# A change to a kernel

A Trainium2 kernel in raw Bass. Each change is traced through the code before it is run; then its result is given, and at the end why.

## The inputs

From the reference program:

~~~python
D_MODEL = 1024
BATCH = 1
SEQ = 256
DEPTH = 1
GRID_W = 64
CTX_LEN = 256
CHUNK = 64
GLA_HEADS = 4
GLA_DK = 64
GLA_DV = 128
GLA_GATE_RANK = 16
GLA_GATE_TAU = 16.0
RET_HEADS = 4
RET_DK = 128
RET_DV = 128
RET_GAMMA_EXP0 = 5
ROPE_BASE = 10000.0
N_EXPERTS = 16
EC_CAPACITY_FACTOR = 2
EXPERT_FF = 1408
N_ADA = 6
EPS = 1e-6
GLA_QK = GLA_HEADS * GLA_DK
GLA_V = GLA_HEADS * GLA_DV
RET_QK = RET_HEADS * RET_DK
RET_V = RET_HEADS * RET_DV
MIX_WIDTH = GLA_V + RET_V
IN_WIDTHS = (GLA_QK, GLA_QK, GLA_V, 2 * GLA_GATE_RANK, GLA_V, RET_QK, RET_QK, RET_V, RET_V)
IN_WIDTH = sum(IN_WIDTHS)
IN_SPLIT_POINTS = tuple(int(p) for p in np.cumsum(IN_WIDTHS)[:-1])
F32 = jnp.float32
DEPTH_2 = 2
D_MIX = D_MODEL
N_MIXERS = 4
GROUP_W = D_MIX // N_MIXERS
N_PARTS = 10
D_IN = N_PARTS * GROUP_W
CONV_A_K = 31
DIFF_HEADS = 4
DIFF_DQK = GROUP_W // (2 * DIFF_HEADS)
DIFF_DV = 2 * DIFF_DQK
ROPE_HALF = DIFF_DQK // 2
Q_BLOCK = 128
CHUNK_2 = 128
SG_GROUPS = 4
CONV_D_K = 3
def setup_inputs(seed=0):
    out = dict(first_inputs(seed))
    for name, value in second_inputs(seed + 1).items():
        if name != "x":
            out[name + "_2"] = value
    return out
def setup_inputs(seed=0):
    import zlib
    import numpy as np
    out = dict(_drawn_inputs(seed))
    spreads = {}
    factors = {'norm1_w': 4.676,
     'gla_gate_b': 5.121,
     'gla_norm_w': 8.0,
     'ret_norm_w': 7.799,
     'norm2_w': 5.976,
     'conv_a_b_2': 8.0,
     'ln_a_g_2': 7.263,
     'ln_a_b_2': 64.0,
     'lam_q1_2': 4.025,
     'lam_k1_2': 5.82,
     'lam_q2_2': 8.0,
     'lam_k2_2': 8.0,
     'subln_g_2': 7.027,
     'sg_ln_g_2': 7.622,
     'sg_ln_b_2': 64.0,
     'sg_b_2': 7.55,
     'norm2_g_2': 3.54}
    for name, (base, spread) in spreads.items():
        noise = np.random.default_rng([zlib.crc32(name.encode()), seed]).standard_normal(out[name].shape)
        drawn = base * np.exp(spread * noise) if base else spread * noise
        out[name] = jnp.asarray(drawn.astype(out[name].dtype))
    for name, factor in factors.items():
        out[name] = (out[name] * factor).astype(out[name].dtype)
    return out
~~~

## The kernel

This version passes the check below. Parts that the changes do not touch are left out, as marked.

~~~python
from contextlib import ExitStack
import numpy as np
import concourse.bass as bass
from concourse import mybir
F32 = mybir.dt.float32
F32R = mybir.dt.float32r
ACT = mybir.ActivationFunctionType
ALU = mybir.AluOpType
AX = mybir.AxisListType
P = 128
T = 256
N2 = 2 * T
D = 1024
KT = D // P
EPS = 1e-6
# ... lines 16 to 25 left out
DQ = 32
# ... lines 27 to 93 left out
def build(nc, ap, out):
    with ExitStack() as ctx:
        TOTAL = 53003
        big = ctx.enter_context(nc.sbuf_tensor("big", [P, TOTAL], F32))
        PB = [ctx.enter_context(nc.psum_tensor(f"bank{i}", [P, 512], F32))[:, :] for i in range(8)]
        BIG_AT = nc.sbuf_base - 4 * TOTAL
        sems = {}
        def S(name):
            if name not in sems:
                sems[name] = ctx.enter_context(nc.semaphore(name))
            return sems[name]
# ... lines 105 to 125 left out
        resid = pers_view("resid", KT, N2)
        h = pers_view("h", KT, N2)
        wr = pers_view("wr", KT, E)
        csil_all = pers_view("csil", 2 * KT * 32 + 10)
# ... lines 130 to 135 left out
        rs = pers_view("rs", N2)
        rm = pers_view("rm", 16)
        w_sq, eps_t = rm[:, 0:8], rm[:, 8:9]
# ... lines 139 to 145 left out
        def v0(name, *dims):
            return view(PERS + names2["v0"][0] + V0_AT[name][0], *dims)
# ... lines 148 to 153 left out
        ident, ones, sel2 = c0("ident", P), c0("ones", P), c0("sel2", 4, 2)
# ... lines 155 to 319 left out
        NWB, WU = 4, KT * P
# ... lines 321 to 361 left out
        def unit1(t, u):
            return t[u % NWB].rearrange("p (k n) -> p k n", k=4)
        def w_unit(n):
# ... lines 365 to 367 left out
            return slot(MLP_SLOT[2 + c], 4, D)[:, :, q * 256:(q + 1) * 256]
        def w_split(t, n, k=KT):
            return t[n % NWB].rearrange("p (k n) -> p k n", k=k)
# ... lines 371 to 394 left out
            def link(ins):
                n[0] += 1
                ins.then_inc(S(name), 1)
                eng.wait_ge(S(name), n[0])
            return link
        def bc(a, axis, shape):
            return a.unsqueeze(axis).to_broadcast(shape)
        def proj1_pairs():
# ... lines 403 to 405 left out
            def tm(dst, p):
                return [(P, 512, 2 * x, 0, "D", dst[:, 2 * x:2 * x + 2, p * 256:(p + 1) * 256], None)
# ... lines 408 to 440 left out
        def proj2_tiles(layer):
# ... lines 442 to 444 left out
            out = [[fm(256, m, "A", tg[:, m, 0:nf], "sigmoid") for m in range(2)]
                   + [fm(0, m, "D", glu[:, m, 0:nf // T, 15:15 + T], ("times", tg[:, m, 0:nf], m)) for m in range(2)],
                   [fm(0, m, "A", tc[:, m, 0:nf], None) for m in range(2)]
                   + [fm(256, m, "D", cx[:, m, 0:nf // T, 1:1 + T], ("times", tc[:, m, 0:nf], m)) for m in range(2)],
                   [fm(0, m, "A", qf[:, m, 0:nf], None) for m in range(2)]
                   + [fm(256, m, "A", kf[:, m, 0:nk], None, nk) for m in range(2)],
                   [(P, nk, True, 0, None, "A", vt[:, m * nk // T:(m + 1) * nk // T, :], None) for m in range(2)]
                   + [fm(256, m, "A", uf[:, m, 0:nf], "gelu") for m in range(2)],
                   [(P, nf, True, 0, None, "A", sv[:, m * nf // T:(m + 1) * nf // T, :], "gelu") for m in range(2)]
# ... lines 454 to 464 stand in the diff
            PROJ2_AT.append(at)
            at += sum(len(g) for g in proj2_tiles(l_))
            OUT2_AT.append(at)
# ... lines 468 to 478 left out
        def n_d(groups):
            return sum(t[5] == "D" for g in groups for t in g)
# ... lines 481 to 511 left out
        def _(sp):
# ... lines 513 to 521 left out
            sp.dma_start(big[:, PERS + names2["v0"][0]:PERS + names2["v0"][0] + V0_N], ap["v0"]).then_inc(S("first_in"), 16)
            sp.dma_start(resid[:, :, 0:T], ap["xT"]).then_inc(S("tokens_in"), 16)
            sp.dma_start(resid[:, :, T:N2], ap["ctxT"]).then_inc(S("tokens_in"), 16)
# ... lines 525 to 590 left out
            def ada2_load(n):
                b = ADA2_BUF[n]
                if n == 5:
                    sp.wait_ge(S("ss"), SS_AT[3] + 1)
# ... lines 595 to 599 left out
            for layer in range(2):
# ... lines 601 to 620 left out
                if layer:
                    sp.wait_ge(S("ss"), SS_AT[5] + 1)
# ... lines 623 to 638 left out
            for q in range(4):
                sp.wait_ge(S("final"), 2 * q + 2)
                sp.dma_start(out[:, 2 * q:2 * q + 2, :], resid[:, 2 * q:2 * q + 2, 0:T]).then_inc(S("stored"), 16)
            sp.wait_ge(S("stored"), 64)
        @block.gpsimd
        def _(pool):
# ... lines 645 to 658 left out
            pool.dma_start(resid[:, :, T:N2], ap["ctx2T"]).then_inc(S("second_in"), 16)
# ... lines 660 to 673 left out
            for v in range(28 + 64):
# ... lines 675 to 678 left out
                elif v < 28:
# ... lines 680 to 685 left out
        def _(pe):
# ... lines 687 to 691 left out
            def mm(o, l, r, start=True, stop=True):
                return nc.tensor.matmul(o, l, r, start=start, stop=stop)
# ... lines 694 to 730 left out
            def ada_step(*chunks):
                ada_columns()
                for i in chunks:
# ... lines 734 to 743 stand in the diff
                    for tt in range(2):
                        for x, t in enumerate(order):
                            m = mm(PB[SS_BANK[k]][:, 2 * tt:2 * tt + 2], sq[:, t, tt * P:(tt + 1) * P], ones[:, 0:2], x == 0, x == 1)
                    m.then_inc(S("ss"), 1)
                    return
                for x, t in enumerate(order):
                    if k == 0:
# ... lines 751 to 760 stand in the diff
                        pe.wait_ge(S("sq_a"), SQ_AT[k] + KT)
                    m = mm(PB[SS_BANK[k]][:, 0:n], ones, sq[:, t, 0:n], x == 0, x == len(order) - 1)
                m.then_inc(S("ss"), 1)
            def spread_rstd(k):
                pe.wait_ge(S("rstd"), COMPACT[k])
# ... lines 766 to 771 stand in the diff
            def bank_free(n):
                if n >= 4:
                    s, v = tiles.emptied(n - 4)
                    pe.wait_ge(s, v)
# ... lines 776 to 788 left out
            norm_sums(0, N2)
# ... lines 790 to 818 left out
            for p, pair in enumerate(proj1_pairs()):
                pe.wait_ge(S("w_lo_ready"), 2 * p + 2 + LEAD)
                for x, (_, N, tt, col, owner, _, _) in enumerate(pair):
# ... lines 822 to 825 left out
                    if tt == "turned":
                        pe.wait_ge(*tiles.emptied(len(proj1_pairs()[0])))
                        for y in range(2):
                            m = nc.tensor.transpose(PB[t % 4][:, y * P:(y + 1) * P], gktm[:, y, col * P:(col + 1) * P], ident)
# ... lines 830 to 854 left out
                if p == 1:
                    q = tiles.add("D")
# ... lines 857 to 1026 left out
                tiles.add("D")
# ... lines 1028 to 1032 left out
                bank_free(tiles.add("D"))
# ... lines 1034 to 1042 left out
            pe.wait_ge(S("tile_out_D"), tiles.owner.count("D"))
# ... lines 1044 to 1102 left out
            def expert_step(i, q):
# ... lines 1104 to 1137 left out
                if q == 5:
                    pe.wait_ge(S("gs_out"), i + 1)
                    mm(PB[4], ident[0:E, i:i + 1].to_broadcast([E, P]), pa).then_inc(S("bc_ps"), 1)
# ... lines 1141 to 1145 left out
            def c_norm_sum():
                for k in range(KT):
                    m = mm(PB[3][:, 0:T], ones, c_mix[:, k, :], k == 0, k == KT - 1)
                m.then_inc(S("ss"), 1)
# ... lines 1150 to 1285 left out
            pe.wait_ge(S("selg_ready"), E)
            scatter(E - 1, 0)
            scatter(E - 1, 1)
            keep_busy(10, 7)
# ... lines 1290 to 1296 stand in the diff
                    keep_busy(4, 5)
                def layer_norm_sums(r):
                    if r == 0:
# ... lines 1300 to 1358 left out
                    if n % 12 and n % 4 == 0:
                        ada_cols(n // 4 - 1)
                    ada_rows(n)
# ... lines 1362 to 1367 stand in the diff
                        pe.wait_ge(S("tile_out_A"), A_TILES_BEFORE[layer] + n_a(proj2_tiles(layer)[:3]))
                        mm(PB[4], c2("rot2", P), qf[:, :, 0:T]).then_inc(S("rope2_ps"), 1)
                        mm(PB[5], c2("rot2", P), kf[:, :, 0:T]).then_inc(S("rope2_ps"), 1)
                    for x, (_, n, tok_major, _, _, owner, _, _) in enumerate(group):
# ... lines 1372 to 1376 left out
                        elif j > 1:
                            unit_product(j, n, tok_major, owner)
                ada_step(ADA2_GAP[layer][0])
                for x in ("A", "D"):
# ... lines 1381 to 1432 left out
                ts = units_begin(20, 4, "D")
# ... lines 1434 to 1450 left out
                for q in range(4, KT):
                    unit_product(20 + q, nf, False, "D")
                pe.wait_ge(*tiles.emptied(OUT2_AT[layer] + 5))
                def context_sums():
# ... lines 1455 to 1457 left out
                    m.then_inc(S("ss"), 1)
                b = dve_split(layer, 28)
                hb = KT + 24 * layer + 2 * KT
                def mlp_pe(i, paired):
# ... lines 1462 to 1482 left out
                    if layer == 0 and paired:
                        pe.wait_ge(S("rms"), 7)
# ... lines 1485 to 1504 left out
        def _(act):
# ... lines 1506 to 1508 left out
            def ada_out(*chunks):
                for i in chunks:
# ... lines 1511 to 1516 left out
                    A(part[:, b % 3, :], PB[ada_bank(i)], ACT.Copy).then_inc(S("ada_part"), 1)
            def norm_sqrt(k, n):
                A(rm[:, 9:10], eps_t, ACT.Sqrt)
                act.wait_ge(S("ss"), SS_AT[k] + 1)
# ... lines 1521 to 1524 left out
                A(rs[:, 0:n], sums, ACT.Sqrt, bias=eps_t, scale=1.0 / D).then_inc(S("rms"), 1)
            def norm_shift(k):
                a = NORMS[k][0]
                layer, _, row = NORM_SETS[a]
                for t in range(KT):
                    act.wait_ge(S("hn"), t + 1)
                    A(h[:, t, 0:T], h[:, t, 0:T], ACT.Identity, bias=modv[:, layer, row - 8 + t, 0:1]).then_inc(S("h_a"), 1)
# ... lines 1532 to 1536 left out
            A(lg[:, 1, :], v0("rdl", 8), ACT.Abs).then_inc(S("exp_log"), 1)
# ... lines 1538 to 1547 left out
            for t in range(4):
                A(h[:, t, :], resid[:, t, :], ACT.Square).then_inc(S("sq_a"), 1)
# ... lines 1550 to 1552 left out
            def w1_high(u):
                if u % 4 == 0:
                    act.wait_ge(S(f"slot_full{u // 4 % 2}"), 16 * (u // 4 % 2 + u // 8 + 1))
                if u >= NWB:
                    act.wait_ge(S("tile_in"), PAIR_END[(u - NWB) // 2])
                A(unit1(w1_hi, u), unit1_raw(u), ACT.Copy).then_inc(S("w_hi_ready"), 1)
# ... lines 1559 to 1576 left out
            for p, pair in enumerate(proj1_pairs()):
                if p == 2:
                    n += 1
                if p == 4:
                    for tt in range(4):
                        act.wait_ge(S("gate_ps"), tt + 1)
                        A(la[:, tt, :], PB[(6, 4)[tt % 2]], ACT.Copy).then_inc(S("gate_out"), 1)
# ... lines 1584 to 1603 left out
                if p == 0:
                    act.wait_ge(S("gate_in"), 32)
                    A(wgz_hi, wgz, ACT.Copy).then_inc(S("wgz_split"), 1)
# ... lines 1607 to 1613 left out
                if p == 6:
                    A(lt, lt, ACT.Ln, bias=1.0).then_inc(S("exp_log"), 1)
                    A(lg[:, 1, :], lg[:, 1, :], ACT.Ln, bias=1.0).then_inc(S("exp_log"), 1)
            act.wait_ge(S("tile_in"), PROJ1_END[-1])
            for n in range(4):
                act.wait_ge(S("decay_ps"), n + 1)
                dst = kw[:, n, :] if n < 2 else ke[:, n - 2, :]
                A(dst, PB[4 + n], ACT.Exp, scale=1 / GATE_TAU).then_inc(S("decay_out"), 1)
            act.wait_ge(S("la_lg_wk"), 2)
            def decays(hh):
                if hh >= 2:
                    act.wait_ge(S("dec_ready"), hh - 1)
                for d in range(2):
                    i_ = A(dec_t[:, hh % 2, d * 512:(d + 1) * 512], c1("rel", 2, 512)[:, d, :], ACT.Exp,
                           scale=lg[:, 0, d * 4 + hh:d * 4 + hh + 1])
# ... lines 1629 to 1638 left out
            A(em, em, ACT.Exp, scale=-1 / GATE_TAU).then_inc(S("decay_out"), 1)
# ... lines 1640 to 1646 left out
            for hp2 in range(2):
                act.wait_ge(S("mixer_ps"), hp2 + 4)
                A(og[:, hp2:GH:2, :], PB[4 + hp2][:, :].rearrange("p (a b) -> p a b", a=2), ACT.Copy).then_inc(S("j_out"), 1)
            for hh in range(RH):
                for d in range(2):
                    i_ = A(rqd[:, hh, d * T:(d + 1) * T], c1("qpos", 2, T)[:, d, :], ACT.Exp,
                           scale=lg[:, 0, d * 4 + hh:d * 4 + hh + 1])
# ... lines 1654 to 1660 left out
            A(rs[:, 0:8], rs[:, 0:8], ACT.Sqrt).then_inc(S("hn_rms"), 1)
            ada_out(20)
            for hh in range(RH):
                act.wait_ge(S("or_ps"), hh + 1)
                A(orr[:, hh, :], PB[6 + hh % 2][:, 0:T], ACT.Copy).then_inc(S("or_out"), 1)
            act.wait_ge(S("hn_step"), 5)
            A(rs[:, 8:16], rs[:, 8:16], ACT.Sqrt).then_inc(S("hn_rms"), 1)
            ada_out(21)
            for mt in range(KT):
                act.wait_ge(S("tile_out_D"), n_d(proj1_tiles()) + 1 + mt + 1)
                A(h[:, mt, 0:T], resid[:, mt, 0:T], ACT.Square).then_inc(S("sq_a"), 1)
# ... lines 1672 to 1676 left out
            for n in range(4):
# ... lines 1678 to 1680 left out
                A(htm_full[:, n % 2, n // 2, :], src, ACT.Copy).then_inc(S("htm_out"), 1)
# ... lines 1682 to 1686 left out
            def gathered(k):
                act.wait_ge(S("xeT_ps"), KT + k + 1)
                A(xeT[:, k, NEAR:E * CAP], PB[k % 4][:, NEAR:E * CAP], ACT.Copy).then_inc(S("xeT_out"), 1)
            C_FUNC = {"gate": ACT.Sigmoid, "u": ACT.Gelu_apprx_tanh, "sv": ACT.Gelu_apprx_tanh}
            C_INTO = {"gate": c_tg, "q": c_q, "k": kf[:, :, T:N2], "cg": c_tc, "u": c_u, "bg": c_bg}
            def expert_step(i, q):
# ... lines 1693 to 1697 left out
                if q == 5:
# ... lines 1699 to 1701 left out
                    A(bcs, PB[4], ACT.Copy).then_inc(S("bcs_out"), 1)
# ... lines 1703 to 1705 left out
                if q == 11:
# ... lines 1707 to 1709 left out
                    A(ye, PB[6][:, 0:256], ACT.Copy).then_inc(S("ye_out"), 1)
            def c_evict(n):
                _, kind, m_ = C_TILES[n]
                act.wait_ge(*c_tile_ready(n))
                bank, func = PB[C_BANK[n]], C_FUNC.get(kind, ACT.Copy)
# ... lines 1715 to 1720 left out
            def c_exps(u):
                act.wait_ge(S("amax"), u + 1)
                for comp in range(2):
                    c_ = 2 * (u % 2) + comp
                    i_ = A(c_E[:, u % 2, comp, :], PB[comp][:, 0:T], ACT.Exp, bias=c_s4[:, 16 + c_:17 + c_],
                           scale=float(DQ) ** -0.5, accum_out=c_s4[:, 20 + c_:21 + c_])
                i_.then_inc(S("exp_done"), 1)
            def c_weights_out(u):
# ... lines 1729 to 1731 left out
                A(c_WT, PB[2][:, 0:T], ACT.Copy).then_inc(S("wt_ready"), 1)
            def ctx_step(step):
                for x, base in enumerate((C_SQ1, C_SQ2)):
                    if step == base:
# ... lines 1736 to 1739 left out
                        A(c_mix[:, 0:4, :], c_x[:, 0:4, :], ACT.Square).then_inc(S("c_sq"), 1)
                    if step == base + 2:
                        act.wait_ge(S("ss"), x + 3)
                        A(c_rs[:, 0, :], PB[3][:, 0:T], ACT.Sqrt, bias=eps_t, scale=1.0 / D).then_inc(S("rms"), 1)
                    if step in (base + 3, base + 4):
                        for t in range(4 * (step - base - 3), 4 * (step - base - 2)):
                            act.wait_ge(S("c_hs"), KT * x + t + 1)
                            A(c_h[:, t, :], c_h[:, t, :], ACT.Identity,
                              bias=modv[:, 1, 24 * x + t, 1:2]).then_inc(S("c_h"), 1)
# ... lines 1749 to 1761 left out
                if step == C_LN - 2:
                    act.wait_ge(S("sv_var"), 1)
                    A(c_s4[:, 12:14], c_s4[:, 12:14], ACT.Sqrt).then_inc(S("sv_std"), 1)
                if step == C_LN + 1:
                    act.wait_ge(S("ln_var"), 1)
                    A(c_rs, c_rs, ACT.Sqrt).then_inc(S("ln_std"), 1)
                if step == C_LN + 2:
                    act.wait_ge(S("ln_out"), 1)
                    for m_ in range(2):
                        i_ = A(c_mix[:, m_, :], c_tg[:, m_, :], ACT.Silu, bias=v2(0, "lab", 2)[:, m_:m_ + 1],
                               scale=v2(0, "lag", 2)[:, m_:m_ + 1])
# ... lines 1773 to 1780 left out
                        A(c_h1[:, r % 2, u_, :], PB[n % 2][:, 0:T], ACT.Relu).then_inc(S("c_relu"), 1)
            for i in range(E):
                for q in range(12):
# ... lines 1784 to 1796 stand in the diff
                    s = j // 4 % 3 if j < 28 else MLP_SEM[0]
                    loads = mlp_loads[layer][s] - (7 - s + 2) // 3 + j // 12 if j < 28 else mlp_loads[layer][s]
                    act.wait_ge(S(f"slot_full{s}"), 16 * (loads + 1))
                if j >= NWB:
                    act.wait_ge(S("tile_in"), PROJ2_AT[layer] + unit_tiles(j - NWB))
                A(proj_split(w_hi, j), proj_unit(layer, j) if j < 28 else w_unit(j - 28), ACT.Copy) \
                    .then_inc(S("w_hi_ready"), 1)
            for layer in range(2):
                nf = T
                k0 = 3 + 2 * layer
                def ada2_out(n):
                    if n % 4 < 3:
                        return
                    act.wait_ge(S("ada2_used"), n + 1)
                    if n > 3:
                        act.wait_ge(S("ada2_cols"), n // 4)
                    A(part2[:, 0:256], PB[7][:, 0:256], ACT.Copy).then_inc(S("ada2_part"), 1)
                def h_high(tiles_):
                    for k in tiles_:
                        A(h_hi[k][:, 0:nf], h[:, k, 0:nf], ACT.Copy).then_inc(S("h_hi_ready"), 1)
# ... lines 1817 to 1831 stand in the diff
                        j = n - PROJ2_AT[layer]
                        if owner == "A":
                            act.wait_ge(S("tile_in"), n + 1)
# ... lines 1835 to 1837 left out
                            scale = float(DQ) ** -0.5 if j in (8, 9) else 1.0
                            total = s4[:, 8 + j - 16:9 + j - 16] if j in (16, 17) else None
                            A(dst, src, FUNC[func], scale=scale, accum_out=total).then_inc(S("tile_out_A"), 1)
                        if j < 18:
                            w_high(layer, j + NWB)
                        n += 1
                        if j == 17:
                            act.wait_ge(S("tile_out_A"), A_TILES_BEFORE[layer] + n_a(proj2_tiles(layer)) - 2)
                            link(A(s4[:, 10:12], s4[:, 8:10], ACT.Copy, scale=-1.0 / GW))
                            for m_ in range(2):
                                i_ = A(sv_dev[:, m_, :], sv[:, m_, :], ACT.Square, bias=s4[:, 10 + m_:11 + m_],
                                       accum_out=s4[:, 12 + m_:13 + m_])
                            link(i_)
                            A(s4[:, 12:14], s4[:, 12:14], ACT.Sqrt, bias=eps_t, scale=1.0 / GW).then_inc(S("sv_std"), 1)
                A(rm[:, 9:10], eps_t, ACT.Exp)
                w_high(layer, 18 + NWB)
                units = attn_units(layer)
                u0 = UNIT_AT[layer]
                def exps(u):
# ... lines 1857 to 1859 left out
                    for comp in range(2):
                        i_ = A(Eb[:, u % 2, comp, :], PB[2 * (u % 2) + comp], ACT.Exp,
                               bias=s4[:, 16 + 2 * (u % 2) + comp:17 + 2 * (u % 2) + comp],
# ... lines 1863 to 1866 left out
                for g in ADA2_GAP[layer]:
                    ada2_out(g)
                for u, (s_, qt, hh) in enumerate(units):
                    if u + 1 < len(units):
                        exps(u + 1)
                    if u == 0:
                        w_high(layer, 19 + NWB)
                    ada2_out(ADA2_UNIT[layer] + u)
                    if u == 7:
                        act.wait_ge(S("ln_var"), layer + 2)
                        A(rs[:, 0:nf], rs[:, 0:nf], ACT.Sqrt).then_inc(S("ln_std"), 1)
# ... lines 1878 to 1880 left out
                    A(weights_to(u), PB[4][:, :].rearrange("p (a b) -> p a b", a=2), ACT.Copy).then_inc(S("wt_ready"), 1)
# ... lines 1882 to 1885 left out
                A(tc, PB[6][:, :].rearrange("p (a b) -> p a b", a=2), ACT.Square).then_inc(S("osq_ready"), 1)
                for g in ADA2_TAIL[layer]:
                    ada2_out(g)
# ... lines 1889 to 1891 left out
                A(rs, PB[4], ACT.Sqrt, bias=eps_t, scale=1.0 / 64).then_inc(S("o_rms"), 1)
                act.wait_ge(S("ln_out"), layer + 2)
                for m_ in range(2):
                    i_ = A(mix[:, m_, 0:nf], acca[:, m_, 0:nf], ACT.Silu,
                           bias=v2(layer, "lab", 2)[:, m_:m_ + 1], scale=v2(layer, "lag", 2)[:, m_:m_ + 1])
# ... lines 1897 to 1901 left out
                for q in range(KT):
                    w_high(layer, 20 + q + NWB)
                    act.wait_ge(S("tile_out_D"), D_TILES_AFTER_OUT[layer] - KT + q + 1)
                    a_, row = NORM_SETS[3 + 2 * layer][0], NORM_SETS[3 + 2 * layer][2]
                    if q == 0:
                        A(r_hi[:, :, T:T + 2], modv[:, a_, row - 8:row, 0:1].to_broadcast([P, KT, 2]), ACT.Copy)
                    A(sq_out[:, q, 0:nf], resid[:, q, 0:nf], ACT.Square).then_inc(S("sq_a"), 1)
                    A(r_hi[:, q, 0:nf], resid[:, q, 0:nf], ACT.Copy, scale=asc[:, 3 + 2 * layer, q, 0:1]) \
                        .then_inc(S("h_hi_ready"), 1)
                    if layer == 0:
                        A(h[:, q, T:N2], resid[:, q, T:N2], ACT.Square).then_inc(S("cx_sq"), 1)
                norm_sqrt(k0 + 1, nf)
                if layer == 0:
                    act.wait_ge(S("ss"), 7)
                    A(rs[:, T:N2], PB[5][:, 0:T], ACT.Sqrt, bias=eps_t, scale=1.0 / D).then_inc(S("rms"), 1)
                def h1_high(i, n):
                    c, q = n // 4, n % 4
                    act.wait_ge(S("h1_sq"), 32 * layer + 8 * i + n + 1)
                    A(h1_hi[c][:, q, 0:nf], h1[:, c, q, 0:nf], ACT.Copy).then_inc(S("h1_hi_ready"), 1)
                def mlp_round(i, last, context=False):
                    for n in range(16):
# ... lines 1923 to 1926 left out
                        if n < 12 or not last:
# ... lines 1928 to 1931 left out
                            A(round_split(w_hi, m), w_unit(m), ACT.Copy).then_inc(S("w_hi_ready"), 1)
# ... lines 1933 to 1938 left out
                        if context and (i, n) in CONTEXT_AT:
                            k = CONTEXT_AT.index((i, n))
                            act.wait_ge(S("cx_scaled"), KT + k + 1)
                            A(h_hi[k][:, T:N2], h[:, k, T:N2], ACT.Identity, bias=modv[:, 2, k, 1:2]).then_inc(S("cx_hi"), 1)
                        if n >= 12 and last:
                            nx = T
                            for dt in (2 * q, 2 * q + 1):
                                act.wait_ge(S("y_out"), 64 * layer + 56 + dt + 1 + 4)
                                A(h[:, dt, 0:nx], resid[:, dt, 0:nx], ACT.Square).then_inc(S("sq_a"), 1)
# ... lines 1948 to 1959 left out
        def _(dve):
# ... lines 1961 to 1964 left out
            def tt(o, a, b, op):
                return V.tensor_tensor(o, a, b, op)
            def norm_apply(k, n, first=0, last_=KT):
                rstd = rstd_ps if k in COMPACT else rs
                a, w, _ = NORMS[k]
                if a is None:
                    for t in range(KT):
                        V.scalar_tensor_tensor(resid[:, t, 0:n], resid[:, t, 0:n],
                                               v0("norms", 8, KT)[:, w, t:t + 1], rstd[:, 0:n], ALU.mult, ALU.mult) \
                            .then_inc(S("final"), 1)
                    return None
                layer, _, row = NORM_SETS[a]
                if k not in SPLIT_NORM:
                    for t in range(KT):
                        i_ = V.scalar_tensor_tensor(h[:, t, 0:T], resid[:, t, 0:T], asc[:, a, t, 0:1], rstd[:, 0:T],
                                                    ALU.mult, ALU.mult)
                        i_.then_inc(S("hn"), 1)
                    return i_
                hh = h_hi if k else hh1
                for t in range(first, last_ + 1):
                    if t < last_:
                        for s_ in range(n // T):
                            c_ = slice(s_ * T, (s_ + 1) * T)
                            i_ = V.scalar_tensor_tensor(h[:, t, c_], resid[:, t, c_], asc[:, a, t, s_:s_ + 1],
                                                        rstd[:, c_], ALU.mult, ALU.mult)
                        i_.then_inc(S("h_scaled"), 1)
                    if t > first:
                        dve.wait_ge(S("h_hi_ready"), H_SPLIT_AT[k] + t)
                        for s_ in range(n // T):
                            c_ = slice(s_ * T, (s_ + 1) * T)
                            i_ = V.scalar_tensor_tensor(h_lo[t - 1][:, c_], h[:, t - 1, c_],
                                                        modv[:, layer, row - 9 + t, s_:s_ + 1],
                                                        hh[t - 1][:, c_].bitcast(F32), ALU.add, ALU.subtract)
                        i_.then_inc(S("h_split"), 1)
            def norm_rest(k, n):
                dve.wait_ge(S("rms"), SS_AT[k] + 1)
                if k in COMPACT:
                    V.reciprocal(rs[:, 0:2], rs[:, 0:2]).then_inc(S("rstd"), 1)
                    dve.wait_ge(S("rstd_ps"), COMPACT[k])
                else:
                    link(V.reciprocal(rs[:, 0:n], rs[:, 0:n]))
                return norm_apply(k, n)
            def add_square(k, t):
                sq = sq_out if ROLLED.get(k) == "out" else h
                dve.wait_ge(S("sq_a"), SQ_AT[k] + t + 1)
                dve.wait_ge(S("sq_d"), SQ_D_AT[k] + t - 1)
                tt(sq[:, 0, 0:T], sq[:, 0, 0:T], sq[:, t, 0:T], ALU.add).then_inc(S("sq_d"), 1)
            TAPS_AT = [0]
            d_out = [n_d(proj1_tiles()) + 1 + KT]
            V.memset(csil_all, 0.0).then_inc(S("set_up"), 1)
            V.memset(eps_t, EPS).then_inc(S("set_up"), 1)
            dve.wait_ge(S("tokens_in"), 32)
            for t in range(4, KT):
                tt(h[:, t, :], resid[:, t, :], resid[:, t, :], ALU.mult).then_inc(S("sq_d"), 1)
# ... lines 2019 to 2037 left out
            dve.wait_ge(S("rms"), 1)
# ... lines 2039 to 2187 left out
            def head_vars(g):
                x = slice(8 * g, 8 * g + 8)
                V.tensor_scalar(rs[:, x], PB[3][:, 128 + 16 * g:144 + 16 * g].rearrange("p (t x) -> p t x", x=2)[:, :, 0],
                                1.0 / P, EPS, ALU.mult, ALU.add).then_inc(S("hn_step"), 1)
            def head_roots(g):
                x = slice(8 * g, 8 * g + 8)
                dve.wait_ge(S("hn_rms"), g + 1)
                link(V.reciprocal(rs[:, x], rs[:, x]))
                tt(view(B1["la"][0] + 1024 * g, 8, P), bc(ident, 1, [P, 8, P]), bc(rs[:, x], 2, [P, 8, P]), ALU.mult) \
                    .then_inc(S("hn_step"), 1)
            def head_mix(g, banks):
                o_, w_, dst = ((og, "gnorm", mix_g), (orr, "rnorm", mix_r))[g]
                for hh in range(4):
                    i_ = V.scalar_tensor_tensor(dst[:, hh, :], o_[:, hh, :], v0(w_, 4)[:, hh:hh + 1],
# ... lines 2202 to 2235 left out
            for mt in range(KT):
                dve.wait_ge(S("tile_in"), n + 1)
                V.scalar_tensor_tensor(resid[:, mt, 0:T], out1_bank(mt), modv[:, 0, 16 + mt, 0:1], resid[:, mt, 0:T],
# ... lines 2239 to 2242 left out
            norm_rest(1, T)
# ... lines 2244 to 2251 left out
            link(V.reciprocal(sm[:, 4:6], sm[:, 2:4]))
# ... lines 2253 to 2270 left out
                            bc(pos[:, x, first:last], 2, [P, n, CAP]), bc(c0("iota32", CAP), 1, [P, n, CAP]), ALU.is_equal)
                i_.then_inc(S("routed"), 1)
            dve.wait_ge(S("router_ps"), 6)
# ... lines 2274 to 2279 stand in the diff
                dve.wait_ge(S("z_ps"), 2 * i + half + 1)
                if i:
                    dve.wait_ge(S("acc_done"), 2 * i)
                for t in range(4 * half, 4 * half + 4):
                    i_ = V.scalar_tensor_tensor(resid[:, t, 0:T], scatter_bank(i, t // 2)[:, (t % 2) * T:(t % 2 + 1) * T],
                                                modv[:, 0, 40 + t, 0:1], resid[:, t, 0:T], ALU.mult, ALU.add)
# ... lines 2286 to 2303 left out
            def c_taps(src, acc, w, x, bias):
                for m_ in range(2):
# ... lines 2306 to 2309 left out
                    elif bias is not None:
                        i_ = V.tensor_scalar(acc[:, m_, :], win, sc, bias[:, m_:m_ + 1], ALU.mult, ALU.add)
# ... lines 2312 to 2323 left out
            def c_weights(u):
                c_ = 20 + 2 * (u % 2)
                dve.wait_ge(S("exp_done"), u + 1)
                link(V.reciprocal(c_s4[:, c_:c_ + 2], c_s4[:, c_:c_ + 2]))
# ... lines 2328 to 2331 left out
            def c_norm_step(x, at):
# ... lines 2333 to 2339 left out
                if at == 2:
                    dve.wait_ge(S("rms"), x + 3)
                    link(V.reciprocal(c_rs[:, 0, :], c_rs[:, 0, :]))
# ... lines 2343 to 2352 left out
            def c_mixer_step(step):
# ... lines 2354 to 2398 left out
                if step == C_LN + 1:
                    dve.wait_ge(S("ln_ps"), 2)
                    V.tensor_scalar(c_rs[:, 0, :], PB[0][:, 0:T], 1.0 / GW, EPS, ALU.mult, ALU.add)
                    dve.wait_ge(S("oss_ps"), 1)
                    V.tensor_scalar(c_rs[:, 1:3, :], PB[1][:, :].rearrange("p (a b) -> p a b", a=2), 1.0 / 64, EPS,
                                    ALU.mult, ALU.add).then_inc(S("ln_var"), 1)
                if step == C_LN + 2:
                    dve.wait_ge(S("ln_std"), 1)
                    link(V.reciprocal(c_rs, c_rs))
# ... lines 2408 to 2425 left out
            def ctx_step(step):
# ... lines 2427 to 2439 left out
                if n is not None and C_TILES[n][0] == "D":
# ... lines 2441 to 2471 left out
                    expert_step(i, q)
                    for step in c_steps_at(12 * i + q):
                        ctx_step(step)
# ... lines 2475 to 2487 stand in the diff
                   proj_split(w_hi, j).bitcast(F32), ALU.subtract).then_inc(S("w_lo_ready"), 1)
            for layer in range(2):
                nf, ns = T, 1
                k0 = 3 + 2 * layer
                def h_low(x):
                    k = MIX_ORDER[x]
                    dve.wait_ge(S("h_hi_ready"), 2 * KT + 24 * layer + x + 1)
# ... lines 2495 to 2511 stand in the diff
                    w_low(1, 3)
                V.tensor_scalar(s4[:, 62:63], v2(layer, "subg", 1), 1.0 - LAM_INIT[layer], None, ALU.mult)
                n = PROJ2_AT[layer]
# ... lines 2515 to 2517 left out
                def taps(src, acc, w, first, last, bias):
                    for x in range(first, last):
                        for m in range(2):
# ... lines 2521 to 2524 left out
                            elif bias is not None:
                                i_ = V.tensor_scalar(acc[:, m, :], win, sc, bias[:, m:m + 1], ALU.mult, ALU.add)
# ... lines 2527 to 2532 left out
                for g, group in enumerate(proj2_tiles(layer)[:2]):
                    for x, (M, N, _, _, _, owner, dst, func) in enumerate(group):
                        if owner == "D":
# ... lines 2536 to 2543 left out
                        w_low(layer, 4 * g + x + NWB)
# ... lines 2545 to 2548 left out
                for j in range(8, 16):
                    w_low(layer, j + NWB)
                    conv_a(3 * j - 16, 3 * j - 13)
                for x, src in enumerate((qf, kf)):
# ... lines 2553 to 2557 left out
                    if x == 0:
                        link(i_)
                        w_low(layer, 16 + NWB)
                i_.then_inc(S("qk2_ready"), 1)
                w_low(layer, 17 + NWB)
# ... lines 2563 to 2575 left out
                def mixer_step(u):
                    if u < 4 and layer == 0:
                        dve.wait_ge(S("r1_ready"), 1)
                        for t in (2 * u, 2 * u + 1):
                            V.scalar_tensor_tensor(resid[:, t, 0:T], resid[:, t, 0:T], v0("norms", 8, KT)[:, 2, t:t + 1],
                                                   rs[:, T:N2], ALU.mult, ALU.mult).then_inc(S("x_in2"), 1)
                    if u == 0:
# ... lines 2583 to 2585 left out
                        link(V.reciprocal(s4[:, 12:12 + nt], s4[:, 12:12 + nt]))
# ... lines 2587 to 2597 left out
                    if u == 3:
                        w_low(layer, 18 + NWB)
# ... lines 2600 to 2653 left out
                def raw_low(k):
                    dve.wait_ge(S("h_hi_ready"), H_SPLIT_AT[k0 + 1] + k + 1)
# ... lines 2656 to 2663 left out
                def modulation2(x):
                    dve.wait_ge(S("ada2_cols"), 3 * x + 3)
                    rows = slice(24 * x, 24 * x + 24)
                    tt(modv[:, 2, rows, :], PB[7][:, 256 + 48 * x:304 + 48 * x].rearrange("p (a b) -> p a b", b=2),
                       bc(v0("bada", 3, 48)[:, 2, rows], 2, [P, 24, 2]), ALU.add).then_inc(S("mod_out"), 1)
# ... lines 2669 to 2684 left out
                dve.wait_ge(S("rms"), SS_AT[k0 + 1] + 1)
# ... lines 2686 to 2708 left out
                def mlp_round(i, last, context=False):
                    for n in range(16):
# ... lines 2711 to 2713 left out
                        if context and i == 0 and n == 9:
                            dve.wait_ge(S("rms"), 7)
# ... lines 2716 to 2722 left out
                        if n < 8:
# ... lines 2724 to 2727 left out
                            tt(h1[:, c, q, 0:nf], up_bank(q)[:, 0:nf], rs[:, 0:nf], ALU.mult).then_inc(S("h1_scaled"), 1)
# ... lines 2729 to 2732 left out
                        if n < 12 or not last:
                            m = (n + NWB) % 16
                            dve.wait_ge(S("w_hi_ready"), split_no(layer, 28) + 16 * i + n + NWB + 1)
# ... lines 2736 to 2753 left out
def pack_inputs(inputs):
    I = {k: np.asarray(v) for k, v in inputs.items()}
# ... lines 2756 to 2764 left out
    norms = [I["norm1_w"][0], I["norm2_w"][0], I["final_norm_w"], I["norm1_g_2"][0], I["norm1_g_2"][1],
# ... lines 2766 to 2831 left out
~~~

## The check

Each version is built for the chip and then run in the instruction-level simulator with its race detector on. The run must end, and the outputs must be finite and agree with the reference within bounds. A version can fail by a data race, a semaphore race, a deadlock, NaN or inf, wrong values, a read of memory that it has not written, or a refusal by the build. The simulator fills memory that was never written with NaN and refuses most reads of bytes that still belong to an earlier tile.

## Change 1, to the kernel above

~~~diff
--- before.py
+++ after.py
@@ -454,11 +454,13 @@
                    + [fm(256, m, "A", bgf[:, m, 0:nf], None) for m in range(2)]]
             return out
         sq_out, ROLLED = view(B4["E"][0], KT, T), {1: "h", 4: "out", 5: "h", 6: "out", 7: "h"}
-        SQ_AT = {0: 0, 1: 4, 3: 12, 4: 24, 5: 32, 6: 40, 7: 48}
-        SQ_D_AT = {0: 0, 1: 4, 3: 10, 4: 16, 5: 22, 6: 28, 7: 34}
+        SQ_AT = {0: 0, 1: 4, 3: 12, 4: 18, 5: 26, 6: 34, 7: 42}
+        SQ_D_AT = {0: 0, 1: 4, 3: 10, 4: 12, 5: 18, 6: 24, 7: 30}
         SS_BANK = {0: 4, 1: 0, 3: 4, 4: 4, 5: 0, 6: 4, 7: 0}
-        COMPACT = {1: 1, 5: 2, 7: 3}
+        COMPACT = {1: 1, 3: 2, 5: 3, 7: 4}
         rstd_ps = PB[4][:, T:N2]
+        w_pair = csil_all[:, 0:2 * KT].rearrange("p (t x) -> p t x", x=2)
+        pair_sums = PB[4][:, 0:4].rearrange("p (a b) -> p a b", b=2)
         SS_AT = {0: 0, 1: 1, 3: 4, 4: 5, 5: 7, 6: 8, 7: 9}
         PROJ2_AT, OUT2_AT, at = [], [], PROJ1_END[-1] + KT
         for l_ in range(2):
@@ -734,10 +736,18 @@
                     ada_rows(i)
             def norm_sums(k, n):
                 sq = sq_out if ROLLED.get(k) == "out" else h
-                if k == 0:
-                    order = range(KT)
-                else:
-                    order = [0, 1, 2, 3, 7, 4] if k == 3 else [0, 7]
+                order = range(KT) if k == 0 else [0, 7]
+                if k == 3:
+                    for t in range(KT):
+                        if t < 6:
+                            pe.wait_ge(S("sq_a"), SQ_AT[3] + t + 1)
+                        else:
+                            pe.wait_ge(S("sq_d"), SQ_D_AT[3] + t - 5)
+                        for tt in range(2):
+                            m = mm(pair_sums[:, tt, :], sq[:, t, tt * P:(tt + 1) * P], w_pair[:, t, :],
+                                   t == 0 and tt == 0, t == KT - 1 and tt == 1)
+                    m.then_inc(S("ss"), 1)
+                    return
                 if k in COMPACT:
                     pe.wait_ge(S("sq_d"), SQ_D_AT[k] + 6)
                     pe.wait_ge(S("sq_a"), SQ_AT[k] + KT)
@@ -751,10 +761,6 @@
                         pe.wait_ge(S("sq_a"), min(t + 1, 4))
                         if t >= 4:
                             pe.wait_ge(S("sq_d"), t - 3)
-                    elif k == 3:
-                        pe.wait_ge(S("sq_a"), SQ_AT[3] + (2 * t + 2 if t < 4 else 12))
-                        if t >= 4:
-                            pe.wait_ge(S("sq_d"), SQ_D_AT[3] + (4 if t == 7 else 6))
                     elif t == 0:
                         pe.wait_ge(S("sq_d"), SQ_D_AT[k] + 6)
                     else:
@@ -766,6 +772,10 @@
                 for tt in range(2):
                     m = mm(rstd_ps[:, tt * P:(tt + 1) * P], rs[:, tt:tt + 1].to_broadcast([P, P]), ident)
                 m.then_inc(S("rstd_ps"), 1)
+                if k == 3:
+                    for tt in range(2):
+                        m = mm(PB[5][:, tt * P:(tt + 1) * P], rs[:, 2 + tt:3 + tt].to_broadcast([P, P]), ident)
+                    m.then_inc(S("r1_ps"), 1)
             def keep_busy(n, bank):
                 for _ in range(n):
                     mm(PB[bank][:, 0:P], ones, ident)
@@ -1290,7 +1300,7 @@
             for layer in range(2):
                 nf = T
                 k0 = 3 + 2 * layer
-                norm_sums(k0, N2 if layer == 0 else T)
+                norm_sums(k0, T)
                 if layer:
                     keep_busy(4, 5)
                     spread_rstd(5)
@@ -1362,6 +1372,7 @@
                 for n in ADA2_FIRST[layer]:
                     ada_step(n)
                 if layer == 0:
+                    spread_rstd(3)
                     keep_busy(10, 6)
                 for g, group in enumerate(proj2_tiles(layer)):
                     if g == 4:
@@ -1784,13 +1795,11 @@
                     expert_step(i, q)
                     for step in c_steps_at(12 * i + q):
                         ctx_step(step)
+            A(rm[:, 9:10], eps_t, ACT.Sqrt)
             for half in range(2):
                 act.wait_ge(S("acc_done"), 2 * E - 1 + half)
-                for t in range(4 * half, 4 * half + 4):
+                for t in range(4 * half, (4, 6)[half]):
                     A(h[:, t, 0:T], resid[:, t, 0:T], ACT.Square).then_inc(S("sq_a"), 1)
-                    if half == 0:
-                        A(h[:, t, T:N2], resid[:, t, 0:T], ACT.Square, scale=v0("norms", 8, KT)[:, 2, t:t + 1]) \
-                            .then_inc(S("sq_a"), 1)
             FUNC = {None: ACT.Copy, "silu": ACT.Silu, "gelu": ACT.Gelu_apprx_tanh, "sigmoid": ACT.Sigmoid}
             def w_high(layer, j):
                 if j % 4 == 0:
@@ -1817,15 +1826,15 @@
                 if layer:
                     norm_sqrt(k0, T)
                 if layer == 0:
-                    for j in range(NWB):
+                    w_high(0, 0)
+                    act.wait_ge(S("rr_var"), 1)
+                    A(rs[:, 0:4], rs[:, 0:4], ACT.Sqrt).then_inc(S("rms"), 1)
+                    for j in range(1, NWB):
                         w_high(0, j)
-                    A(rm[:, 9:10], eps_t, ACT.Sqrt)
-                    act.wait_ge(S("rr_var"), 1)
-                    A(rs[:, 0:T], rs[:, 0:T], ACT.Sqrt).then_inc(S("rms"), 1)
-                    ada2_out(0)
-                    A(rs[:, T:N2], PB[4][:, 0:T], ACT.Sqrt, bias=eps_t, scale=1.0 / D).then_inc(S("r1_std"), 1)
-                    ada2_out(1)
                 norm_high(k0)
+                if layer == 0:
+                    act.wait_ge(S("r1_ps"), 1)
+                    A(rs[:, T:N2], PB[5][:, 0:T], ACT.Copy).then_inc(S("r1_ready"), 1)
                 n = PROJ2_AT[layer]
                 for group in proj2_tiles(layer):
                     for M, N, tok_major, _, _, owner, dst, func in group:
@@ -2274,6 +2283,8 @@
             V.tensor_copy(pa[:, 0:T], PB[6][0:E, 0:T]).then_inc(S("routed"), 1)
             modulation(len(BATCHES), [(1, 0, 48)], 3)
             scales(2, 3)
+            V.memset(w_pair[:, :, 0], 1.0 / D)
+            V.tensor_scalar(w_pair[:, :, 1], w_sq, 1.0 / D, None, ALU.mult)
             link(tt(asc[:, 2, :, 0:1], asc[:, 2, :, 0:1], v0("norms", 8, KT)[:, 2, :].unsqueeze(2), ALU.mult))
             dve.wait_ge(S("routed"), 9)
             def accumulate(i, half):
@@ -2475,13 +2486,8 @@
             accumulate(E - 1, 0)
             accumulate(E - 1, 1)
             dve.wait_ge(S("acc_done"), 2 * E)
-            for t in range(4, KT):
-                V.scalar_tensor_tensor(h[:, t, T:N2], resid[:, t, 0:T], w_sq[:, t:t + 1], resid[:, t, 0:T],
-                                       ALU.mult, ALU.mult).then_inc(S("sq_d"), 1)
-            dve.wait_ge(S("sq_a"), SQ_AT[3] + 11)
-            for t in (5, 6):
-                dve.wait_ge(S("sq_d"), SQ_D_AT[3] + t - 1)
-                tt(h[:, 4, :], h[:, 4, :], h[:, t, :], ALU.add).then_inc(S("sq_d"), 1)
+            for t in range(6, KT):
+                tt(h[:, t, 0:T], resid[:, t, 0:T], resid[:, t, 0:T], ALU.mult).then_inc(S("sq_d"), 1)
             def w_low(layer, j):
                 dve.wait_ge(S("w_hi_ready"), split_no(layer, j + 1))
                 tt(proj_split(w_lo, j), proj_unit(layer, j) if j < 28 else w_unit(j - 28),
@@ -2495,17 +2501,18 @@
                     tt(h_lo[k][:, 0:nf], h[:, k, 0:nf], h_hi[k][:, 0:nf].bitcast(F32), ALU.subtract) \
                         .then_inc(S("h_split"), 1)
                 if layer == 0:
-                    for j in range(2):
-                        w_low(0, j)
                     dve.wait_ge(S("ss"), SS_AT[3] + 1)
-                    link(V.tensor_scalar(rs[:, T:N2], PB[4][:, 0:T], EPS / D, EPS * EPS, ALU.mult, ALU.add))
-                    V.scalar_tensor_tensor(rs[:, 0:T], PB[4][:, T:N2], 1.0 / D, rs[:, T:N2], ALU.mult, ALU.add) \
+                    link(V.tensor_scalar(rs[:, 2:4], pair_sums[:, :, 0], EPS, None, ALU.add))
+                    V.scalar_tensor_tensor(rs[:, 0:2], rs[:, 2:4], EPS, pair_sums[:, :, 1], ALU.mult, ALU.add) \
                         .then_inc(S("rr_var"), 1)
+                    w_low(0, 0)
+                    dve.wait_ge(S("rms"), SS_AT[3] + 1)
+                    V.reciprocal(rs[:, 0:4], rs[:, 0:4]).then_inc(S("rstd"), 1)
+                    w_low(0, 1)
+                    dve.wait_ge(S("rstd_ps"), COMPACT[3])
+                    norm_apply(3, T)
                     w_low(0, 2)
-                    norm_rest(3, T)
                     w_low(0, 3)
-                    dve.wait_ge(S("r1_std"), 1)
-                    V.reciprocal(rs[:, T:N2], rs[:, T:N2]).then_inc(S("r1_ready"), 1)
                 else:
                     w_low(1, 2)
                     norm_rest(k0, T)
~~~

### Trace

1. Hunks in order.
- H1: `SQ_AT` from k=4 down by 6, `SQ_D_AT` by 4; `COMPACT` gains 3:2, shifts 5 and 7; `w_pair` = `csil_all[:, 0:16]` as [128,8,2]; `pair_sums` = `PB[4][:, 0:4]` as [128,2,2].
- H2, H3: PE k=3 sums become 16 matmuls of 2 columns into bank 4; old k=3 waits go.
- H4: `spread_rstd(3)` also writes `PB[5][:, 0:256]`, increments `r1_ps`.
- H5, H6: `norm_sums(k0, T)`; `spread_rstd(3)` after the `ADA2_FIRST` steps.
- H7: ACT writes `rm[:, 9:10]`, squares t=0..5 only.
- H8: ACT Sqrt on `rs[:, 0:4]`; `ada2_out(0)`, `ada2_out(1)` removed; copy `PB[5]` to `rs[:, T:N2]`, `r1_ready`.
- H9: DVE fills `w_pair` by a memset and a `tensor_scalar`.
- H10: DVE squares t=6,7.
- H11: DVE works on `rs[:, 0:4]`, `rstd`, `rstd_ps`, then `norm_apply(3, T)`.

2. Counts. `sq_a`: 12 before k=3, plus 4+2 squares gives 18 = `SQ_AT[4]`; then 8 each: 26, 34, 42. `sq_d`: 10+2 = 12 = `SQ_D_AT[4]`; then 6 each. PE waits: t=0 `sq_a`≥13, t=5 ≥18, t=6 `sq_d`≥11, t=7 ≥12. Each matches the producer of `h[:, t]`. `ss` and `rms` still get one increment for k=3, so `SS_AT[3]+1` = 5 holds. `rstd` and `rstd_ps` run 1 (k=1), 2 (k=3), 3, 4, as `COMPACT` now says.

3. Accumulation flags. Two groups share bank 4, columns 0:2 and 2:4. Does the second lose its sum? At t=0,tt=0 start is set: bits of the whole bank clear, columns 0:2 overwritten. At t=0,tt=1 no start: bits clear on 2:4, overwritten. From t=1 both add. The Trainium skill, PSUM — Partial Sum Buffer, names this idiom as working: start only on the first matmul in the bank, disjoint columns. Both conditions hold, all four quadrants written.

4. Arithmetic. Column 0 = Σx²/D, column 1 = Σw²x²/D per token. `rs[:, 2:4]` = col0 + EPS. `rs[:, 0:2]` = EPS·(col0+EPS) + col1. Old: EPS/D·Σx² + EPS² + Σw²x²/D. The same. After Sqrt and reciprocal, `rs[:, 0:2]` is the combined rstd, `rs[:, 2:4]` = 1/sqrt(Σx²/D+EPS), the old `r1` value. The `scalar_tensor_tensor` takes one PSUM input; legal. The `link` orders its read of `rs[:, 2:4]`.

5. Bank 4 and 5 order. DVE reads `pair_sums` after `ss`≥5, increments `rr_var`; ACT Sqrt increments `rms`; DVE reciprocal increments `rstd`=2; PE `pe.wait_ge(S("rstd"), COMPACT[k])` then writes `PB[4][:, 256:512]`. The chain closes the write after the read. `norm_apply(3, T)` takes `rstd_ps` since 3 is in `COMPACT`, after `rstd_ps`≥2; PE meanwhile writes banks 5 and 6. ACT overwrites `rs[:, 256:512]` after `r1_ps`≥1, disjoint from `rs[:, 0:4]`. PE's next writes to banks 4 and 5 at `g == 4` wait `tile_out_A`, incremented by ACT instructions behind the copy.

6. Removed `ada2_out(0)` and `(1)`: n%4 is 0 and 1, below 3, so each returned at once; no wait goes. `r1_std` loses both its increment and its wait. Deadlock? PE runs `ada_step` over `ADA2_FIRST[0]` before `spread_rstd(3)`, and DVE now holds `w_low(0, 2)` behind `rstd_ps`. The waits inside `ada_rows` are left out; no printed wait forms a cycle.

7. ACT warm-up `A(rm[:, 9:10], eps_t, ACT.Sqrt)` moves before the squares. Its same-engine neighbours writing `rm[:, 9:10]` are `norm_sqrt(1)` long before and the Exp warm-up later; ACT waits on its own semaphores such as `tile_out_A` lie between for the later one. It carries no increment, and nothing printed reads the column.

8. `w_pair`, who writes and what orders it. Writers: `V.memset(w_pair[:, :, 0], 1.0 / D)` on columns 0,2,..,14 and `V.tensor_scalar(w_pair[:, :, 1], w_sq, ...)` on 1,3,..,15, neither with an increment. Is PE's read ordered? The next line is `link(tt(asc...))`: DVE waits on that instruction, later increments `acc_done`, ACT waits `acc_done`≥31, increments `sq_a`≥13, PE reads `w_pair[:, 0, :]`. The DVE queue is FIFO, so the read after write is covered through the link.

9. The other direction: earlier readers of `csil_all[:, 0:16]`. `csil_all` spans 2·8·32+10 = 522 columns and is zeroed at set-up, then used by the modulation matmuls. Model 1 rows are done when `modulation(len(BATCHES), [(1, 0, 48)], 3)` has waited. But `ada_rows(n)` still runs later: `ada_step(n)` over `ADA2_FIRST`, `ADA2_GAP`, feeding `modv[:, 2]` in `modulation2`. Does it read columns 0:16? The views on `csil_all` (lines 130 to 135) are left out. Size 2·KT·32 suggests two sets of 256 columns; which set the second model uses is not printed, so nothing is claimed.

10. The source `w_sq` = `rm[:, 0:8]`. Its writer is left out. The old reader sat after the expert loop, at `acc_done`≥32; the new read sits before the loop, two lines after `scales(2, 3)`. If the write lies before this place, the read is fine; if it lies in the loop region, the read meets unwritten memory. No printed line of the expert loop or of its DVE steps writes `rm`, and `w_sq` depends on `v0("norms")` alone, loaded by an early DMA.

11. The two new DVE writes are neighbours with no wait. They touch interleaved, disjoint elements: byte 8t for the memset, 8t+4 for the `tensor_scalar`. No element is written twice. The earlier `V.memset(csil_all, 0.0).then_inc(S("set_up"), 1)` carries an increment and many DVE links lie between. Both operands are fp32, 4-byte aligned, partition from dim 0, step 2.

12. `h` use. PE reads `h[:, t, 0:T]` until `ss`=5; `norm_apply(3)` rewrites `h` after `ss`≥5. Shapes: stationary [128,128], moving [128,2], output [128,2]; the compact path at k=1 builds with the same shape from `ones[:, 0:2]`, and `w_pair[:, t, :]` is two contiguous fp32 values. PE's first write to bank 4 at `norm_sums(3)` follows `sq_a`≥13, hence `acc_done`≥31 only; DVE's `accumulate(15, 1)` may still read `scatter_bank`. The old first matmul waited `sq_a`≥14, also only after half 0, into the same bank; `scatter_bank` is left out.

13. Weighing. Counts, flags, arithmetic and the bank 4 and 5 chains close on printed lines; no printed line shows a certain fault. Open items rest on unseen lines: the reuse of `csil_all[:, 0:16]` (race or wrong values), the writer of `w_sq`, and `ada_rows` waits. The riskiest new access is the `w_pair` write over `csil_all`; its read by PE is closed by `link(tt(asc[:, 2, :, 0:1], ...))` with the `acc_done` and `sq_a` chain. The version is expected to pass, with a data race the next most likely result.

Verdict before the run: it passes the check (chance of passing: 62 in 100).

### Result

The version passed the check. It also gave the right result on a Trainium2 chip.

## Why change 1 passed

A near version failed with a data race:

~~~text
PsumBankConflict: PSUM bank conflict (core 0): DVE READ(bank4) and the earlier PE WRITE(bank4) both use PSUM bank 4, partitions 0-31, and nothing orders them: the earlier instruction is PE instruction #4421 and engine DVE is only synchronized with PE instructions through #4419.
Prior Instruction I-6115 :  PE Matmult out=[dt.float32@bank4_set+128:[[512, 128], [1, 128]]] in=[dt.float32@big_set+46392:[[53003, 128], [1, 128]], dt.float32@big_set+52478:[[53003, 128], [0, 128]]] start_tensor_calc=True stop_tensor_calc=True tile_size=(128, 128) tile_position=(0, 0)  update:S[r1_ps]++1
[cut]
~~~

From that version to this one:

~~~diff
--- before.py
+++ after.py
@@ -775,5 +775,5 @@
                 if k == 3:
                     for tt in range(2):
-                        m = mm(PB[4][:, tt * P:(tt + 1) * P], rs[:, 2 + tt:3 + tt].to_broadcast([P, P]), ident)
+                        m = mm(PB[5][:, tt * P:(tt + 1) * P], rs[:, 2 + tt:3 + tt].to_broadcast([P, P]), ident)
                     m.then_inc(S("r1_ps"), 1)
             def keep_busy(n, bank):
@@ -1835,5 +1835,5 @@
                 if layer == 0:
                     act.wait_ge(S("r1_ps"), 1)
-                    A(rs[:, T:N2], PB[4][:, 0:T], ACT.Copy).then_inc(S("r1_ready"), 1)
+                    A(rs[:, T:N2], PB[5][:, 0:T], ACT.Copy).then_inc(S("r1_ready"), 1)
                 n = PROJ2_AT[layer]
                 for group in proj2_tiles(layer):
~~~

The tightest place is the `if k == 3:` branch of `spread_rstd`. PE increments `rstd_ps` after two matmuls into `rstd_ps = PB[4][:, T:N2]`, then issues two more matmuls ending in `r1_ps`. DVE waits only `dve.wait_ge(S("rstd_ps"), COMPACT[3])` and starts `norm_apply(3, T)`, which reads bank 4, so the two extra matmuls are unordered against that read.

The near version aimed them at `PB[4][:, tt * P:(tt + 1) * P]`. Its message names `I-6115`, a matmul to `bank4_set+128` of 128 columns with `update:S[r1_ps]++1`: the tt=1 trip. It is PE #4421, and DVE is synchronized through #4419, two earlier, which fits the last `rstd_ps` matmul. The printed text does not name the DVE reader; likely it is the `scalar_tensor_tensor` of `norm_apply`. Written columns 128:256 and read columns 256:512 are disjoint.

The deciding rule comes from the Trainium skill, PSUM — Partial Sum Buffer, and the message agrees: two engines on one bank and quadrant collide even on disjoint columns, so the guard goes by bank.

`mm(PB[5][:, tt * P:(tt + 1) * P], ...)` keeps this version right: the write lands outside DVE's bank, and ACT copies from `PB[5][:, 0:T]` only after `act.wait_ge(S("r1_ps"), 1)`. The near version on a chip: not run.

The trace in hindsight. Step 5 decided it: DVE reads bank 4 after `rstd_ps` reaches 2 while "PE meanwhile writes banks 5 and 6". It did not single out that bank choice; step 13 named the `w_pair` write as riskiest. Steps 6, 9, 10 and 12 rested on left-out lines; step 10's claim that `w_sq` depends on `v0("norms")` alone was a guess, its writer being unprinted. The simulator pass settles those doubts for the check: no cycle through `ada_rows`, no race or wrong value from reusing `csil_all[:, 0:16]`, `w_sq` written in time, no conflict with `scatter_bank`.

To carry over: when a change adds matmuls after the increment that releases a PSUM reader on another engine, check that they write a different bank from the one being read or are ordered against that read; disjoint columns of the same bank and quadrant do not protect the read.
